# MoE token dispatch: fewer tokens per expert visit, with the visit count, the rank step and the slot table adjusted to match

A Trainium2 kernel in raw Bass, reviewed for correctness before it was run.

## The reference

~~~python
import jax
import jax.numpy as jnp
from jax import lax
import numpy as np
D_MODEL = 1024
BATCH = 1
SEQ = 256
DEPTH = 2
DEC_BATCH = 8
DEC_SEQ = 1
PAST_LEN = 2048
PAGE_SIZE = 128
D_POOL = D_MODEL // 2
N_POOL_GROUPS = 4
POOL_GROUP = D_POOL // N_POOL_GROUPS
POOL_WINDOWS = (2, 4, 8, 16)
POOL_BUF = max(POOL_WINDOWS) - 1
D_CONV = D_MODEL // 2
CONV_WIDTH = 31
CONV_BUF = CONV_WIDTH - 1
D_LRU = D_MODEL // 2
N_LRU_BLOCKS = 8
LRU_BLOCK = D_LRU // N_LRU_BLOCKS
LRU_CONV_WIDTH = 4
LRU_CONV_BUF = LRU_CONV_WIDTH - 1
LRU_C = 8.0
N_BRANCH = 3
IN_COLS = D_POOL + 2 * D_CONV + 2 * D_LRU + N_BRANCH * D_MODEL
D_FF = 2816
N_EXPERTS = 8
TOP_K = 2
D_EXPERT = 3584
N_DENSE = (DEPTH + 1) // 2
N_MOE = DEPTH // 2
ALPHA = (2.0 * DEPTH) ** 0.25
BETA = (8.0 * DEPTH) ** -0.25
LN_EPS = 1e-5
kernel_name = "hybrid_pool_conformer_rglru_decoder_step"
def layer_norm(x, g, b):
    xf = x.astype(jnp.float32)
    mu = jnp.mean(xf, axis=-1, keepdims=True)
    var = jnp.mean(jnp.square(xf - mu), axis=-1, keepdims=True)
    y = (xf - mu) * lax.rsqrt(var + LN_EPS) * g.astype(jnp.float32) + b.astype(jnp.float32)
    return y.astype(x.dtype)
def causal_depthwise_conv(u, prev, w, b):
    width = w.shape[0]
    u_ext = jnp.concatenate([prev.astype(u.dtype), u], axis=1)
    y = lax.conv_general_dilated(
        u_ext, w[:, None, :].astype(u.dtype), window_strides=(1,), padding='VALID',
        dimension_numbers=('NWC', 'WIO', 'NWC'), feature_group_count=u.shape[-1])
    return y + b, u_ext[:, u_ext.shape[1] - (width - 1):]
def pool_mixer(u, prev, start_pos, w_pool, scale):
    B, T, _ = u.shape
    u_ext = jnp.concatenate([prev.astype(u.dtype), u], axis=1)
    cs = jnp.cumsum(u_ext.astype(jnp.float32), axis=1)
    cs = jnp.concatenate([jnp.zeros((B, 1, D_POOL), jnp.float32), cs], axis=1)
    end = cs[:, POOL_BUF + 1:]
    pos = (start_pos + jnp.arange(T))[:, None]
    groups = []
    for g, w in enumerate(POOL_WINDOWS):
        sl = slice(g * POOL_GROUP, (g + 1) * POOL_GROUP)
        start = cs[:, POOL_BUF + 1 - w:POOL_BUF + 1 - w + T, sl]
        cnt = jnp.minimum(w, pos + 1).astype(jnp.float32)
        groups.append((end[..., sl] - start) / cnt)
    pooled = jnp.concatenate(groups, axis=-1) - u.astype(jnp.float32)
    pooled = pooled.astype(u.dtype).reshape(B, T, N_POOL_GROUPS, POOL_GROUP)
    mixed = jnp.einsum('btgc,gcd->btgd', pooled, w_pool).reshape(B, T, D_POOL) * scale
    return mixed, u_ext[:, T:]
def rg_lru(xc, h0, start_pos, w_a, b_a, w_x, b_x, lam):
    B, T, _ = xc.shape
    xb = xc.reshape(B, T, N_LRU_BLOCKS, LRU_BLOCK)
    r = jax.nn.sigmoid((jnp.einsum('btnc,ncd->btnd', xb, w_a).reshape(B, T, D_LRU) + b_a).astype(jnp.float32))
    i = jax.nn.sigmoid((jnp.einsum('btnc,ncd->btnd', xb, w_x).reshape(B, T, D_LRU) + b_x).astype(jnp.float32))
    log_a = -LRU_C * r * jax.nn.softplus(-lam.astype(jnp.float32))
    reset = ((start_pos + jnp.arange(T)) == 0)[None, :, None]
    mult = jnp.where(reset, 1.0, jnp.sqrt(-jnp.expm1(2.0 * log_a)))
    a = jnp.where(reset, 0.0, jnp.exp(log_a))
    bterm = mult * i * xc.astype(jnp.float32)
    bterm = bterm.at[:, 0].add(a[:, 0] * h0.astype(jnp.float32))
    def combine(left, right):
        a1, b1 = left
        a2, b2 = right
        return a1 * a2, a2 * b1 + b2
    _, h = lax.associative_scan(combine, (a, bterm), axis=1)
    return h, h[:, -1]
def swiglu(x, w_gate, w_up, w_down):
    return (jax.nn.silu(x @ w_gate) * (x @ w_up)) @ w_down
def moe_swiglu(x, router, w_gate, w_up, w_down):
    B, T, D = x.shape
    xt = x.reshape(B * T, D)
    logits = (xt @ router).astype(jnp.float32)
    top_vals, top_idx = lax.top_k(logits, TOP_K)
    gates = jax.nn.softmax(top_vals, axis=-1)
    combine = jnp.sum(jax.nn.one_hot(top_idx, N_EXPERTS, dtype=jnp.float32) * gates[..., None], axis=1)
    y = jnp.zeros((B * T, D), jnp.float32)
    for e in range(N_EXPERTS):
        y_e = swiglu(xt, w_gate[e], w_up[e], w_down[e])
        y = y + combine[:, e:e + 1] * y_e.astype(jnp.float32)
    return y.astype(x.dtype).reshape(B, T, D)
def setup_inputs(seed: int = 0) -> dict:
    key = jax.random.key(seed)
    ks = list(jax.random.split(key, 40))
    kit = iter(ks)
    def nrm(shape, scale):
        return jax.random.normal(next(kit), shape, jnp.float32) * scale
    def gain(shape):
        return 1.0 + nrm(shape, 0.05)
    x_prompt = nrm((BATCH, SEQ, D_MODEL), 1.0)
    x_sample = nrm((DEC_BATCH, DEC_SEQ, D_MODEL), 1.0)
    state_pool = nrm((DEPTH, DEC_BATCH, POOL_BUF, D_POOL), 1.0)
    state_conv = nrm((DEPTH, DEC_BATCH, CONV_BUF, D_CONV), 0.5)
    state_lru_conv = nrm((DEPTH, DEC_BATCH, LRU_CONV_BUF, D_LRU), 1.0)
    state_lru_h = nrm((DEPTH, DEC_BATCH, D_LRU), 0.5)
    w_in = nrm((DEPTH, D_MODEL, IN_COLS), D_MODEL ** -0.5)
    b_gate = nrm((DEPTH, N_BRANCH * D_MODEL), 0.02)
    w_pool = nrm((DEPTH, N_POOL_GROUPS, POOL_GROUP, POOL_GROUP), POOL_GROUP ** -0.5)
    pool_scale = gain((DEPTH, D_POOL))
    conv_w = nrm((DEPTH, CONV_WIDTH, D_CONV), CONV_WIDTH ** -0.5)
    conv_b = nrm((DEPTH, D_CONV), 0.02)
    conv_ln_g = gain((DEPTH, D_CONV))
    conv_ln_b = nrm((DEPTH, D_CONV), 0.02)
    lru_conv_w = nrm((DEPTH, LRU_CONV_WIDTH, D_LRU), LRU_CONV_WIDTH ** -0.5)
    lru_conv_b = nrm((DEPTH, D_LRU), 0.02)
    lru_wa = nrm((DEPTH, N_LRU_BLOCKS, LRU_BLOCK, LRU_BLOCK), LRU_BLOCK ** -0.5)
    lru_ba = nrm((DEPTH, D_LRU), 0.02)
    lru_wx = nrm((DEPTH, N_LRU_BLOCKS, LRU_BLOCK, LRU_BLOCK), LRU_BLOCK ** -0.5)
    lru_bx = nrm((DEPTH, D_LRU), 0.02)
    a0 = jax.random.uniform(next(kit), (DEPTH, D_LRU), jnp.float32, 0.9, 0.999)
    lru_lambda = jnp.log(a0) - jnp.log1p(-a0)
    w_br_pool = nrm((DEPTH, D_POOL, D_MODEL), D_POOL ** -0.5)
    w_br_conv = nrm((DEPTH, D_CONV, D_MODEL), D_CONV ** -0.5)
    w_br_lru = nrm((DEPTH, D_LRU, D_MODEL), D_LRU ** -0.5)
    w_out = nrm((DEPTH, D_MODEL, D_MODEL), BETA * D_MODEL ** -0.5)
    ln1_g = gain((DEPTH, D_MODEL))
    ln1_b = nrm((DEPTH, D_MODEL), 0.02)
    ln2_g = gain((DEPTH, D_MODEL))
    ln2_b = nrm((DEPTH, D_MODEL), 0.02)
    ffn_w_gate = nrm((N_DENSE, D_MODEL, D_FF), D_MODEL ** -0.5)
    ffn_w_up = nrm((N_DENSE, D_MODEL, D_FF), D_MODEL ** -0.5)
    ffn_w_down = nrm((N_DENSE, D_FF, D_MODEL), BETA * D_FF ** -0.5)
    moe_router = nrm((N_MOE, D_MODEL, N_EXPERTS), D_MODEL ** -0.5)
    moe_w_gate = nrm((N_MOE, N_EXPERTS, D_MODEL, D_EXPERT), D_MODEL ** -0.5)
    moe_w_up = nrm((N_MOE, N_EXPERTS, D_MODEL, D_EXPERT), D_MODEL ** -0.5)
    moe_w_down = nrm((N_MOE, N_EXPERTS, D_EXPERT, D_MODEL), BETA * D_EXPERT ** -0.5)
    return {
        "x_prompt": x_prompt, "x_sample": x_sample,
        "state_pool": state_pool, "state_conv": state_conv,
        "state_lru_conv": state_lru_conv, "state_lru_h": state_lru_h,
        "w_in": w_in, "b_gate": b_gate, "w_pool": w_pool, "pool_scale": pool_scale,
        "conv_w": conv_w, "conv_b": conv_b, "conv_ln_g": conv_ln_g, "conv_ln_b": conv_ln_b,
        "lru_conv_w": lru_conv_w, "lru_conv_b": lru_conv_b, "lru_wa": lru_wa, "lru_ba": lru_ba,
        "lru_wx": lru_wx, "lru_bx": lru_bx, "lru_lambda": lru_lambda,
        "w_br_pool": w_br_pool, "w_br_conv": w_br_conv, "w_br_lru": w_br_lru, "w_out": w_out,
        "ln1_g": ln1_g, "ln1_b": ln1_b, "ln2_g": ln2_g, "ln2_b": ln2_b,
        "ffn_w_gate": ffn_w_gate, "ffn_w_up": ffn_w_up, "ffn_w_down": ffn_w_down,
        "moe_router": moe_router, "moe_w_gate": moe_w_gate, "moe_w_up": moe_w_up,
        "moe_w_down": moe_w_down,
    }
def reference(x_prompt, x_sample, state_pool, state_conv, state_lru_conv, state_lru_h,
              w_in, b_gate, w_pool, pool_scale, conv_w, conv_b, conv_ln_g, conv_ln_b,
              lru_conv_w, lru_conv_b, lru_wa, lru_ba, lru_wx, lru_bx, lru_lambda,
              w_br_pool, w_br_conv, w_br_lru, w_out, ln1_g, ln1_b, ln2_g, ln2_b,
              ffn_w_gate, ffn_w_up, ffn_w_down, moe_router, moe_w_gate, moe_w_up, moe_w_down):
    def mixer(l, x, prev_pool, prev_conv, prev_lru_conv, h0, start_pos):
        B, T, _ = x.shape
        proj = jnp.einsum('btd,dc->btc', x, w_in[l])
        o1 = D_POOL
        o2 = o1 + D_CONV
        o3 = o2 + D_CONV
        o4 = o3 + D_LRU
        o5 = o4 + D_LRU
        u_pool = proj[..., :o1]
        u_val = proj[..., o1:o2]
        u_glu = proj[..., o2:o3]
        u_lru = proj[..., o3:o4]
        u_gelu = proj[..., o4:o5]
        u_gate = proj[..., o5:]
        y_a, new_pool = pool_mixer(u_pool, prev_pool, start_pos, w_pool[l], pool_scale[l])
        y_a = y_a @ w_br_pool[l]
        glu = u_val * jax.nn.sigmoid(u_glu)
        c, new_conv = causal_depthwise_conv(glu, prev_conv, conv_w[l], conv_b[l])
        y_b = jax.nn.silu(layer_norm(c, conv_ln_g[l], conv_ln_b[l])) @ w_br_conv[l]
        xc, new_lru_conv = causal_depthwise_conv(u_lru, prev_lru_conv, lru_conv_w[l], lru_conv_b[l])
        h, h_last = rg_lru(xc, h0, start_pos, lru_wa[l], lru_ba[l], lru_wx[l], lru_bx[l], lru_lambda[l])
        y_c = (h.astype(x.dtype) * jax.nn.gelu(u_gelu)) @ w_br_lru[l]
        gates = jax.nn.sigmoid((u_gate + b_gate[l]).astype(jnp.float32)).astype(x.dtype)
        gates = gates.reshape(B, T, N_BRANCH, D_MODEL)
        merged = gates[:, :, 0] * y_a + gates[:, :, 1] * y_b + gates[:, :, 2] * y_c
        return merged @ w_out[l], new_pool, new_conv, new_lru_conv, h_last.astype(h0.dtype)
    def trunk(x, prev_pool, prev_conv, prev_lru_conv, h0, start_pos):
        pools, convs, lconvs, hs = [], [], [], []
        for l in range(DEPTH):
            m, sp, sc, slc, sh = mixer(l, x, prev_pool[l], prev_conv[l], prev_lru_conv[l], h0[l], start_pos)
            pools.append(sp)
            convs.append(sc)
            lconvs.append(slc)
            hs.append(sh)
            x = layer_norm(ALPHA * x + m, ln1_g[l], ln1_b[l])
            if l % 2 == 0:
                f = swiglu(x, ffn_w_gate[l // 2], ffn_w_up[l // 2], ffn_w_down[l // 2])
            else:
                f = moe_swiglu(x, moe_router[l // 2], moe_w_gate[l // 2], moe_w_up[l // 2], moe_w_down[l // 2])
            x = layer_norm(ALPHA * x + f, ln2_g[l], ln2_b[l])
        return x, jnp.stack(pools), jnp.stack(convs), jnp.stack(lconvs), jnp.stack(hs)
    nb = x_prompt.shape[0]
    dt = x_prompt.dtype
    y_prompt, pool_p, conv_p, lconv_p, h_p = trunk(
        x_prompt,
        jnp.zeros((DEPTH, nb, POOL_BUF, D_POOL), dt),
        jnp.zeros((DEPTH, nb, CONV_BUF, D_CONV), dt),
        jnp.zeros((DEPTH, nb, LRU_CONV_BUF, D_LRU), dt),
        jnp.zeros((DEPTH, nb, D_LRU), state_lru_h.dtype),
        0)
    y_sample, pool_s, conv_s, lconv_s, h_s = trunk(
        x_sample, state_pool, state_conv, state_lru_conv, state_lru_h, PAST_LEN)
    return (y_prompt, y_sample, pool_p, conv_p, lconv_p, h_p, pool_s, conv_s, lconv_s, h_s)
_drawn_inputs = setup_inputs
def setup_inputs(seed=0):
    import zlib
    import numpy as np
    out = dict(_drawn_inputs(seed))
    spreads = {}
    factors = {'b_gate': 8.0,
     'pool_scale': 2.925,
     'conv_b': 5.454,
     'conv_ln_g': 3.665,
     'conv_ln_b': 7.371,
     'lru_ba': 8.0,
     'lru_bx': 7.777}
    for name, (base, spread) in spreads.items():
        noise = np.random.default_rng([zlib.crc32(name.encode()), seed]).standard_normal(out[name].shape)
        drawn = base * np.exp(spread * noise) if base else spread * noise
        out[name] = jnp.asarray(drawn.astype(out[name].dtype))
    for name, factor in factors.items():
        out[name] = (out[name] * factor).astype(out[name].dtype)
    return out
~~~

## The kernel before

This version passed the check below.

Parts that the change does not touch are left out, as marked.

~~~python
from contextlib import ExitStack
import concourse.bass as bass
from concourse import mybir
P = 128
D = 1024
KT = D // P
TP, NS_ = 256, 8
T = TP + NS_
L = 2
C4 = 4
DB = C4 * P
CW, LW, PW = 31, 4, 16
WINDOWS = (2, 4, 8, 16)
IN_COLS = DB * 5 + 3 * D
D_FF, D_EX, NE = 2816, 3584, 8
ALPHA = (2.0 * L) ** 0.25
EPS = 1e-5
WS = 64.0
CAP = 128
SLOTS = 3
PIECE = 4096
AHEAD = 2
# ... lines 23 to 25 left out
ALU = mybir.AluOpType
ACT = mybir.ActivationFunctionType
X = mybir.AxisListType.X
VEC_B = ["pool_scale", "conv_b", "conv_ln_g", "conv_ln_b", "lru_conv_b", "lru_ba", "lru_bx", "lru_lambda"]
NR = len(VEC_B) + CW + LW
VEC_D = ["ln1_g", "ln1_b", "ln2_g", "ln2_b"]
NQ = 3 + len(VEC_D)
C_ID, C_IO, C_TR, C_IC, C_IX, C_ALL = 0, P, P + CAP, 2 * P + CAP, 2 * P + CAP + 64, 2 * P + CAP + 72
IN_ORDER = [("glu", 2), ("val", 1), ("lru", 3), ("pool", 0), ("gelu", 4),
# ... lines 35 to 37 left out
MIX = len(IN_ORDER)
NF = D_FF // P
FG = [4] * (NF // 4) + ([NF % 4] if NF % 4 else [])
DG = [8, 8, NF - 16]
FFN = 2 * len(FG) + 2 * len(DG)
PRE = 2 * MIX + FFN
NC = D_EX // 512
VISIT = 3 * NC
# ... lines 46 to 55 left out
def psum_plan():
    used = [0] * 8
    place = {}
    turn = [0]
    def put(name, bank=None):
        if bank is None:
            bank = turn[0] % 8
            turn[0] += 1
# ... lines 64 to 124 left out
PER_VISIT = [4, 4, 4, 4, 1, 1, 5, 6]
def trunk_kernel(nc, A, O):
    place, base = psum_plan()
    order = visit_order()
    with ExitStack() as ctx:
        def sb(name, shape, dt=F32):
            return ctx.enter_context(nc.sbuf_tensor(name, shape, dt))
        def sem(name):
            return ctx.enter_context(nc.semaphore(name))
# ... lines 134 to 151 left out
        ident = consts[:, C_ID:C_ID + P]
        iota = consts[:, C_IO:C_IO + CAP]
        tri = consts[:, C_TR:C_TR + P]
        inv_cnt = consts[:, C_IC:C_IC + 64].rearrange("p (g w) -> p g w", g=4)
        idx_w = consts[:, C_IX:C_IX + NE]
        ones = sb("ones", [P, P])
        ones_d = sb("ones_d", [P, P])
# ... lines 159 to 166 left out
        stat = sb("stat", [P, 3, T])
        w_rt = sb("w_rt", [P, KT, NE])
        visits_i = sb("visits_i", [P, 1], I32)
        route = sb("route", [P, 12, 3, NE])
        route1 = sb("route1", [P, 8, 3])
        rank = sb("rank", [P, 3, NE])
        gate_split = sb("gate_split", [P, 3, NE, 2], F16)
        gate_slot = sb("gate_slot", [P, 1])
        ident16 = sb("ident16", [P, P], F16)
        ARENA = 12600
        arena = sb("arena", [P, ARENA])
        at = [0]
        def carve(shape, dt=F32, start=None):
            n = 1
            for s in shape:
                n *= s
            words = n if dt == F32 else (n + 1) // 2
            o = at[0] if start is None else start
            at[0] = o + words
            assert at[0] <= ARENA
# ... lines 187 to 226 left out
        xtl = carve([3, D], F16)
        xgh = carve([KT, CAP], F16)
        xgl = carve([KT, CAP], F16)
        silu_e = carve([2, 512])
        h_e = carve([2, 512])
# ... lines 232 to 234 left out
        yl = carve([D], F16)
        onehot = carve([3, CAP], F16)
        onehot_t = carve([T], F16)
        gsel = carve([3, 2], F16)
        y_rows = carve([3, D])
        ps = ctx.enter_context(nc.psum_tensor("ps", [P, 8, 512], F32))
# ... lines 241 to 246 left out
        S = {n: sem(n) for n in names}
# ... lines 248 to 282 left out
        def piece_done(eng, n):
            last = last_tile[n]
            if last is None:
                eng.wait_ge(S["down_used"], down_no[n])
            else:
# ... lines 288 to 340 left out
        for half in range(2):
            for g in range(len(DG)):
                n = MIX + 2 * len(FG) + half * len(DG) + g
                last_tile[n] = ("fd", 4 * half + 3) if g == len(DG) - 1 else None
                if g < len(DG) - 1:
                    down_no[n] = len(down_no) + 1
# ... lines 347 to 349 left out
        def _(sp):
# ... lines 351 to 359 left out
            def visit(v):
                e = v % NE
                for m in range(VISIT):
                    n = PRE + m
                    sp.wait_ge(S["lo_done"], v * VISIT + (n - SLOTS + 1))
                    load(*visit_piece(bass.ds(e, 1), m), n % SLOTS)
            with sp.Fori(0, NE) as v:
                visit(v)
            sp.wait_ge(S["visits_ready"], 1)
            nv = sp.value_load(visits_i[0:1, 0:1], min_val=NE, max_val=3 * NE)
            with sp.If(nv > NE):
                with sp.Fori(NE, nv) as v:
                    visit(v)
            sp.nop()
# ... lines 374 to 432 left out
        def _(pe):
# ... lines 434 to 458 left out
            for l in range(L):
                R = 4 * (CW - 1)
# ... lines 461 to 467 left out
                R = NS_ * (PW - 1)
# ... lines 469 to 600 left out
            for i in range(3):
                n = P if i < 2 else NS_
                for k in range(KT):
                    t = mm(bank("logits")[0:n, i * NE:(i + 1) * NE], x[:, k, i * P:i * P + n], w_rt[:, k, :],
                           start=(k == 0), stop=(k == KT - 1))
            t.then_inc(full_of("logits"), 1)
# ... lines 607 to 620 left out
            for i in range(3):
                n = P if i < 2 else NS_
                for q in range(i):
                    mm(rk[0:n, i * NE:(i + 1) * NE], ones[:, 0:n], mask[:, q, :], start=(q == 0), stop=False)
                mm(rk[0:n, i * NE:(i + 1) * NE], tri[0:n, 0:n], mask[0:n, i, :], start=(i == 0), stop=True)
            for i in range(3):
                n = P if i < 2 else NS_
                t = mm(rk[:, 3 * NE:4 * NE], ones[0:n, :], mask[0:n, i, :], start=(i == 0), stop=(i == 2))
            t.then_inc(full_of("ranks"), 1)
            def gather(v, in_loop):
                pe.wait_ge(S["onehot_ready"], v + 1)
                for part, rows, banks in (("gath_hi", xth, (6, 7)), ("gath_lo", xtl, (1, 3))):
                    for h, b in enumerate(banks):
                        if in_loop is None:
                            empty(pe, (part, h))
                        else:
                            pe.wait_ge(*in_visit(bank_free, b, in_loop, PER_VISIT[b] - 2))
                        for k in range(4):
                            for i in range(3):
                                t = mm(ps[:, b, k * CAP:(k + 1) * CAP],
                                       rows[:, i, (4 * h + k) * P:(4 * h + k + 1) * P],
                                       onehot[:, i, :], start=(i == 0), stop=(i == 2))
# ... lines 643 to 652 left out
            for i in range(3):
                for h in range(2):
                    read_out(pe, ("xtok", i, h))
            gather(0, None)
            pe.wait_ge(S["visits_ready"], 1)
            nv = pe.value_load(visits_i[0:1, 0:1], min_val=NE, max_val=3 * NE)
            with pe.Fori(0, nv) as v:
                def slot_of(m):
                    return (PRE + m) % SLOTS
                def gate_up(c):
# ... lines 663 to 665 left out
                    for kind in "gu":
# ... lines 667 to 670 left out
                        for j in range(4):
                            for k in range(KT):
                                t = mm3(ps[:, b, j * CAP:(j + 1) * CAP], wh(slot_of(m), k, j * P, (j + 1) * P, 512),
                                        wl(slot_of(m), k, j * P, (j + 1) * P, 512), xgh[:, k, :], xgl[:, k, :],
                                        k == 0, k == KT - 1)
# ... lines 676 to 739 left out
        def _(act):
# ... lines 741 to 921 left out
            act.wait_ge(S["gd_ready"], 1)
            fn(route1[:, 4, :], route1[:, 3, :], ACT.Sigmoid)
            fn(route1[:, 5, :], route1[:, 3, :], ACT.Sigmoid, scale=-1.0).then_inc(S["gs_ready"], 1)
            def gather_hi(v, wait):
                for h in range(2):
# ... lines 927 to 936 left out
            act.wait_ge(S["visits_ready"], 1)
            nv = act.value_load(visits_i[0:1, 0:1], min_val=NE, max_val=3 * NE)
            def visit_done(m):
                kind, c = order[m % VISIT]
# ... lines 941 to 982 left out
        def _(dve):
            V = nc.vector
            own = Steps(dve, S["dve"])
            def lo(n):
# ... lines 987 to 991 left out
                V.scalar_tensor_tensor(w_lo[:, sl, 0:tiles * width], stage[:, sl, 0:tiles * width], WS,
                                       w_hi[:, sl, 0:tiles * width], ALU.mult, ALU.subtract).then_inc(S["lo_done"], 1)
            def norm(q, mean, msq, scale, split):
                if mean[0] == "tail":
# ... lines 996 to 1004 left out
                dve.wait_ge(S["m2_ready"], q + 1)
                V.tensor_tensor(stat[:, 1, :], sq, stat[:, 0, :], ALU.subtract).then_inc(read[1][0], 1)
                dve.wait_ge(*read[1])
                V.tensor_scalar(stat[:, 1, :], stat[:, 1, :], 0.0, EPS * scale * scale, ALU.max,
                                ALU.add).then_inc(S["var_ready"], 1)
                for j in range(KT):
                    t = V.tensor_tensor(z[:, j, :], z[:, j, :], mu, ALU.subtract)
                t.then_inc(read[0][0], 1)
                dve.wait_ge(S["std_ready"], q + 1)
# ... lines 1014 to 1017 left out
                if split:
                    for j in range(KT):
                        dve.wait_ge(S["x_hi"], (q + 1) * KT + j + 1)
                        V.tensor_tensor(xl[:, j, :], x[:, j, :], xh[:, j, :], ALU.subtract).then_inc(S["x_split"], 1)
            V.memset(ones[:], 1.0)
            V.memset(ones_d[:], 1.0 / D)
            own.did(V.memset(ones_b[:], 1.0 / DB))
            for k in range(KT):
                n = ("xT", k)
                dve.wait_ge(S["x_hi"], k + 1)
                V.tensor_tensor(xl[:, k, :], bank(n)[:, 0:T], xh[:, k, :], ALU.subtract).then_inc(free_of(n), 1)
            lo(0)
            for l in range(L):
# ... lines 1031 to 1061 left out
            dve.wait_ge(S["sp_exp"], 1)
            own.then(V.tensor_scalar(spt[:, 2], spt[:, 1], 2.0, None, ALU.add))
            own.then(V.reciprocal(spt[:, 3], spt[:, 2]))
            own.then(V.tensor_tensor(spt[:, 2], spt[:, 1], spt[:, 3], ALU.mult))
            own.then(V.tensor_tensor(spt[:, 3], spt[:, 2], spt[:, 2], ALU.mult))
            own.then(V.tensor_scalar(spt[:, 4], spt[:, 3], 1.0 / 15, 1.0 / 13, ALU.mult, ALU.add))
            for k in (11, 9, 7, 5, 3, 1):
                own.then(V.tensor_tensor(spt[:, 4], spt[:, 4], spt[:, 3], ALU.mult))
                own.then(V.tensor_scalar(spt[:, 4], spt[:, 4], 1.0 / k, None, ALU.add))
            own.then(V.tensor_tensor(spt[:, 4], spt[:, 4], spt[:, 2], ALU.mult))
            own.then(V.tensor_scalar(spt[:, 5], lam, -1.0, 0.0, ALU.mult, ALU.max))
            own.then(V.scalar_tensor_tensor(spt[:, 3], spt[:, 4], 2.0, spt[:, 5], ALU.mult, ALU.add))
            V.tensor_scalar(sp4[:, :, :], spt[:, 3], 4.0, None, ALU.mult).then_inc(S["sp_done"], 1)
            for l in range(L):
                b0 = mixer_piece(l)
# ... lines 1077 to 1089 left out
                def window_conv(win, taps, width, out, bias, done):
                    for j in range(C4):
                        w = taps(l, j, 0, width).unsqueeze(1).to_broadcast([P, NS_, width])
                        own.then(V.tensor_tensor(prod[:, :, 0:width], win[:, l, j, :, :], w, ALU.mult))
                        own.then(V.tensor_reduce(out[:, j, TP:T], prod[:, :, 0:width], X, ALU.add))
                        V.tensor_scalar(out[:, j, TP:T], out[:, j, TP:T], vec(bias, l, j), None,
                                        ALU.add).then_inc(S[done], 1)
                def merge(s, done):
# ... lines 1098 to 1116 left out
                for s, what in enumerate(IN_ORDER):
# ... lines 1118 to 1137 left out
                                if k == 0:
                                    read_out(dve, ("mix", l, s, j))
                                    i = V.tensor_scalar(xc[:, j, 0:TP], src, lru_tap(l, j, k), vec("lru_conv_b", l, j),
                                                        ALU.mult, ALU.add)
                                else:
                                    own.after(tap_at[j])
                                    i = V.scalar_tensor_tensor(xc[:, j, 0:TP], src, lru_tap(l, j, k),
                                                               xc[:, j, 0:TP], ALU.mult, ALU.add)
                                tap_at[j] = own.did(i)
                        window_conv(lru_s, lru_tap, LW, xc, "lru_conv_b", "xc_ready")
                        conv_taps(0, 3)
                    if s == 3:
                        conv_taps(3, 10)
                    if s == 4:
                        for j in range(C4):
                            read_out(dve, ("mix", l, 3, j))
                            src, w = upool[:, j, :], 1
                            E_ = PW - 1 + TP
                            while w < WINDOWS[j]:
                                dst = wsum[:, (w.bit_length() - 1) % 2, :]
                                lo_ = 2 * w - 1
                                own.then(V.tensor_tensor(dst[:, lo_:E_], src[:, lo_:E_], src[:, lo_ - w:E_ - w],
                                                         ALU.add))
                                src, w = dst, 2 * w
                            own.then(V.scalar_tensor_tensor(pooled[:, j, 0:TP], src[:, PW - 1:], 1.0 / w,
                                                            upool[:, j, PW - 1:], ALU.mult, ALU.subtract))
                            o2 = wsum[:, w.bit_length() % 2, 0:PW]
                            own.then(V.tensor_tensor(o2, src[:, PW - 1:2 * PW - 1], inv_cnt[:, j, :], ALU.mult))
                            own.then(V.tensor_tensor(pooled[:, j, 0:PW], o2, upool[:, j, PW - 1:2 * PW - 1],
                                                     ALU.subtract))
                            own.then(V.tensor_reduce(pooled[:, j, TP:T], pool_s[:, l, j, :, PW - w:PW], X, ALU.add))
                            V.scalar_tensor_tensor(pooled[:, j, TP:T], pooled[:, j, TP:T], 1.0 / w,
                                                   pool_s[:, l, j, :, PW - 1], ALU.mult,
                                                   ALU.subtract).then_inc(S["pooled_ready"], 1)
                        conv_taps(10, 13)
                    if s == 5:
                        conv_taps(13, 19)
                    if s == 6:
                        for j in range(C4):
                            read_out(dve, ("pm", l, j))
                            V.tensor_tensor(brl[:, j, :], y_pool[:, j, :], brh[:, j, :],
                                            ALU.subtract).then_inc(S["br_ready"], 1)
                        dve.wait_ge(S["tanh_ready"], (l + 1) * C4)
                        dve.wait_ge(S["packed"], 8 * l + 4)
                        own.then(V.tensor_scalar(rq, rt, 1.0, None, ALU.add))
                        n = own.did(V.reciprocal(rq, rq))
                        own.after(n)
                        V.tensor_scalar(a_lru, rq, 2.0, -1.0, ALU.mult, ALU.add).then_inc(S["q_ready"], 1)
                        dve.wait_ge(S["q_ready"], l + 1)
                        own.did(V.memset(a_lru[:, :, 0:1], 0.0))
                        own.then(V.tensor_tensor(ig, ig, xc, ALU.mult))
                        dve.wait_ge(S["root_ready"], l + 1)
                        own.then(V.tensor_tensor(rq, rq, rt, ALU.mult))
                        own.then(V.memset(rq[:, :, 0:1], 0.5))
                        own.then(V.scalar_tensor_tensor(ig, ig, 2.0, rq, ALU.mult, ALU.mult))
                    if s == 7:
                        merge(s, None)
                        dve.wait_ge(S["packed"], 8 * l + 6)
                        for j in range(C4):
                            V.tensor_tensor_scan(hseq[:, j, 0:TP], a_lru[:, j, 0:TP], ig[:, j, 0:TP], 0.0, ALU.mult,
                                                 ALU.add)
                        own.then(V.tensor_tensor(a_lru[:, :, TP:T], a_lru[:, :, TP:T], h0_s[:, l, :, :], ALU.mult))
                        V.tensor_tensor(hseq[:, :, TP:T], a_lru[:, :, TP:T], ig[:, :, TP:T],
                                        ALU.add).then_inc(S["h_ready"], 1)
                        dve.wait_ge(S["h_ready"], l + 1)
                        for j in range(C4):
                            read_out(dve, ("mix", l, 4, j))
                        V.tensor_tensor(rq, hseq, gelu, ALU.mult).then_inc(S["hg_ready"], 1)
                        conv_taps(19, 23)
                    if s == 8:
                        for j in range(C4):
                            dve.wait_ge(S["br_hi"], 2 * l * C4 + j + 1)
                            V.tensor_tensor(brl[:, j, :], rq[:, j, :], brh[:, j, :],
                                            ALU.subtract).then_inc(S["br_ready"], 1)
                        conv_taps(23, 28)
                    if s == 9:
                        conv_taps(28, CW)
                        window_conv(win_s, conv_tap, CW, conv, "conv_b", "conv_done")
                    if s == 10:
                        merge(s, "merge_done")
                    if s == 12:
                        filled(dve, ("cmean", l))
                        filled(dve, ("csq", l))
                        dve.wait_ge(S["cm2_ready"], l + 1)
                        mu = bank(("cmean", l))[:, 0:T]
                        V.tensor_tensor(stat[:, 1, :], bank(("csq", l))[:, 0:T], stat[:, 0, :],
                                        ALU.subtract).then_inc(free_of(("csq", l)), 1)
                        read_out(dve, ("csq", l))
                        V.tensor_scalar(stat[:, 1, :], stat[:, 1, :], 0.0, EPS, ALU.max, ALU.add
                                        ).then_inc(S["cvar_ready"], 1)
                        for j in range(C4):
                            t = V.tensor_tensor(conv[:, j, :], conv[:, j, :], mu, ALU.subtract)
                        t.then_inc(free_of(("cmean", l)), 1)
                        dve.wait_ge(S["cstd_ready"], l + 1)
                        read_out(dve, ("cmean", l))
                        own.then(V.reciprocal(stat[:, 0, :], stat[:, 2, :]))
                        for j in range(C4):
                            V.tensor_tensor(conv[:, j, :], conv[:, j, :], stat[:, 0, :],
                                            ALU.mult).then_inc(S["cv_ready"], 1)
                        for j in range(C4):
                            dve.wait_ge(S["br_hi"], (2 * l + 1) * C4 + j + 1)
                            V.tensor_tensor(brl[:, j, :], conv_sq[:, j, :], brh[:, j, :],
                                            ALU.subtract).then_inc(S["br_ready"], 1)
                    if s == 13:
                        merge(s, "mg_ready")
                        for d in range(KT):
                            dve.wait_ge(S["mg_hi"], l * KT + d + 1)
                            V.tensor_tensor(xl[:, d, :], merged[:, d, :], xh[:, d, :],
                                            ALU.subtract).then_inc(S["mg_split"], 1)
                    if kind == "out":
                        for j in range(4):
                            name = ("mix", l, s, j)
                            d = what[1] * 4 + j
                            filled(dve, name)
                            V.scalar_tensor_tensor(z[:, d, :], x[:, d, :], WS * ALPHA, bank(name)[:, 0:T], ALU.mult,
                                                   ALU.add).then_inc(free_of(name), 1)
                norm(2 * l, ("mean1", l), ("msq1", l), WS, l == 0)
                if l == 0:
                    n = MIX
                    f = 0
                    for g, nf in enumerate(FG):
                        lo(n + AHEAD)
                        lo(n + 1 + AHEAD)
                        for j in range(nf):
                            fg, fu = ("fg", g, j), ("fu", g, j)
                            read_out(dve, fg)
                            if g:
                                dve.wait_ge(S["f_split"], f - 4 + j + 1)
                            filled(dve, fu)
                            V.scalar_tensor_tensor(h_d[:, j, :], bank(fu)[:, 0:T], 1 / WS, silu_d[:, j, :], ALU.mult,
                                                   ALU.mult).then_inc(free_of(fu), 1)
                        for j in range(nf):
                            dve.wait_ge(S["f_hi"], f + j + 1)
                            V.tensor_tensor(hdl[:, f + j, :], h_d[:, j, :], hdh[:, f + j, :],
                                            ALU.subtract).then_inc(S["f_split"], 1)
                        n += 2
                        f += nf
                    for half in range(2):
                        for g in range(len(DG)):
                            lo(n + AHEAD)
                            n += 1
                        for j in range(4 * half, 4 * half + 4):
                            name = ("fd", j)
                            filled(dve, name)
                            V.scalar_tensor_tensor(z[:, j, :], x[:, j, :], WS * ALPHA, bank(name)[:, 0:T], ALU.mult,
                                                   ALU.add).then_inc(free_of(name), 1)
                    norm(1, ("mean2", 0), ("msq2", 0), WS, True)
            own.did(V.memset(yh[:, :], 0.0))
            own.did(V.memset(yl[:, :], 0.0))
            own.did(V.memset(onehot_t, 0.0))
            own.did(V.memset(gate_slot[:, :], 0.0))
            own.did(V.memset(xtl[:, 2, :], 0.0))
            V.memset(xth[:, 2, :], 0.0).then_inc(S["rows_zeroed"], 1)
            V.memset(gsel[:, :, :], 0.0).then_inc(S["e_split"], 1)
            lg = route[:, 1]
            own.then(V.memset(lg, 0.0))
            filled(dve, "logits")
            own.did(V.tensor_copy(lg[:, 0:2, :], bank("logits")[:, 0:2 * NE].rearrange("p (i e) -> p i e", i=2)))
            V.tensor_copy(lg[0:NS_, 2, :], bank("logits")[0:NS_, 2 * NE:3 * NE]).then_inc(free_of("logits"), 1)
            read_out(dve, "logits")
            big = [P, 3, NE]
            def largest(src, sel, m):
                own.then(V.tensor_reduce(m, src, X, ALU.max))
                own.then(V.tensor_tensor(route[:, 8], src, m.unsqueeze(2).to_broadcast(big), ALU.is_equal))
                own.then(V.tensor_tensor(route[:, 8], route[:, 8], idx_w.unsqueeze(1).to_broadcast(big), ALU.mult))
                own.then(V.tensor_reduce(route1[:, 7, :], route[:, 8], X, ALU.max))
                own.then(V.tensor_tensor(sel, route[:, 8], route1[:, 7, :].unsqueeze(2).to_broadcast(big),
                                         ALU.is_equal))
            largest(lg, route[:, 2], route1[:, 0, :])
            own.then(V.scalar_tensor_tensor(route[:, 3], route[:, 2], -1e30, lg, ALU.mult, ALU.add))
            largest(route[:, 3], route[:, 4], route1[:, 1, :])
            V.tensor_tensor(route[:, 0], route[:, 2], route[:, 4], ALU.add).then_inc(S["mask_ready"], 1)
            V.tensor_tensor(route1[:, 3, :], route1[:, 0, :], route1[:, 1, :], ALU.subtract).then_inc(S["gd_ready"], 1)
            dve.wait_ge(S["gs_ready"], 1)
            own.then(V.tensor_tensor(route[:, 5], route[:, 2], route1[:, 4, :].unsqueeze(2).to_broadcast(big), ALU.mult))
            own.then(V.tensor_tensor(route[:, 6], route[:, 4], route1[:, 5, :].unsqueeze(2).to_broadcast(big), ALU.mult))
            own.then(V.tensor_tensor(route[:, 7], route[:, 5], route[:, 6], ALU.add))
            own.then(V.tensor_copy(gate_split[:, :, :, 0], route[:, 7]))
            own.did(V.tensor_tensor(gate_split[:, :, :, 1], route[:, 7], gate_split[:, :, :, 0], ALU.subtract))
            dve.wait_ge(S["mask_ready"], 1)
            own.then(V.memset(rank[:, :, :], -1.0))
            filled(dve, "ranks")
            rk = bank("ranks")
            own.did(V.tensor_tensor(route[:, 9, 0:2, :], rk[:, 0:2 * NE].rearrange("p (i e) -> p i e", i=2),
                                    route[:, 0, 0:2, :], ALU.mult))
            own.then(V.tensor_tensor(route[0:NS_, 9, 2, :], rk[0:NS_, 2 * NE:3 * NE], route[0:NS_, 0, 2, :], ALU.mult))
            own.did(V.tensor_scalar(rank[:, 0:2, :], route[:, 9, 0:2, :], 1.0, None, ALU.subtract))
            own.then(V.tensor_scalar(rank[0:NS_, 2, :], route[0:NS_, 9, 2, :], 1.0, None, ALU.subtract))
            V.tensor_reduce(route1[:, 6, 0:1], rk[:, 3 * NE:4 * NE], X, ALU.max).then_inc(free_of("ranks"), 1)
            read_out(dve, "ranks")
            own.then(V.tensor_scalar(route1[:, 6, 1:2], route1[:, 6, 0:1], float(CAP), float(NE), ALU.is_gt, ALU.mult))
            own.then(V.tensor_scalar(route1[:, 6, 2:3], route1[:, 6, 0:1], float(2 * CAP), float(NE), ALU.is_gt,
                                     ALU.mult))
            own.then(V.tensor_tensor(route1[:, 6, 1:2], route1[:, 6, 1:2], route1[:, 6, 2:3], ALU.add))
            V.tensor_scalar(visits_i[:, :], route1[:, 6, 1:2], float(NE), None, ALU.add).then_inc(S["visits_ready"], 1)
            for i in range(3):
                n = P if i < 2 else NS_
                for h in range(2):
                    name = ("xtok", i, h)
                    q = 2 * i + h + 1
                    dve.wait_ge(S["xt_hi"], q)
                    V.tensor_tensor(xtl[0:n, i, h * 512:(h + 1) * 512], bank(name)[0:n, :],
                                    xth[0:n, i, h * 512:(h + 1) * 512], ALU.subtract).then_inc(free_of(name), 1)
            def select(v, col):
                dve.wait_ge(S["rank_next"], v)
                for i in range(3):
                    V.tensor_scalar(onehot[:, i, :], iota, rank[:, i, col], None, ALU.is_equal)
                t = V.tensor_copy(gsel, gate_split[:, :, col, :])
                t.then_inc(S["onehot_ready"], 1)
                dve.wait_ge(S["onehot_ready"], v + 1)
                V.tensor_scalar(rank[:, :, col], rank[:, :, col], float(CAP), None, ALU.subtract
                                ).then_inc(S["rank_next"], 1)
            def gather_lo(wait):
                for h in range(2):
                    b = 1 + 2 * h
                    wait(dve, "gath_lo", h, b)
                    V.tensor_copy(xgl[:, 4 * h:4 * h + 4, :], ps[:, b, :].rearrange("p (k c) -> p k c", k=4)
                                  ).then_inc(bank_free[b], 1)
            def y_lo(v):
                for h in range(2):
                    dve.wait_ge(S["y_hi"], 2 * v + (h + 1))
                    V.scalar_tensor_tensor(yl[:, h * 512:(h + 1) * 512], ps[:, 4 + h, :], gate_slot[:, 0:1],
                                           yh[:, h * 512:(h + 1) * 512], ALU.mult, ALU.subtract
                                           ).then_inc(bank_free[4 + h], 1)
            select(0, slice(0, 1))
            for j in range(KT):
                n = own.did(V.tensor_scalar(z[:, j, :], x[:, j, :], WS * ALPHA, None, ALU.mult))
            for h in range(2):
                empty(dve, ("y_init", h))
                V.memset(ps[:, 4 + h, :], 0.0).then_inc(bank_full[4 + h], 1)
            own.after(n)
            gather_lo(lambda e, part, h, b: filled(e, (part, h)))
            nv = dve.value_load(visits_i[0:1, 0:1], min_val=NE, max_val=3 * NE)
            def scatter_add(v):
                for d in range(KT):
                    b = 6 + d % 2
                    dve.wait_ge(*in_visit(bank_full, b, v, d // 2))
                    t = V.tensor_tensor(z[:, d, :], z[:, d, :], ps[:, b, 0:T], ALU.add)
                    t.then_inc(bank_free[b], 1)
            with dve.Fori(0, nv) as v:
                def lo_v(m):
                    if m >= VISIT:
                        return
                    n = PRE + m
                    dve.wait_ge(S["hi_done"], v * VISIT + (n + 1))
                    V.scalar_tensor_tensor(w_lo[:, n % SLOTS, :], stage[:, n % SLOTS, :], WS, w_hi[:, n % SLOTS, :],
                                           ALU.mult, ALU.subtract).then_inc(S["lo_done"], 1)
                lo_v(0)
                lo_v(1)
                y_lo(v)
                for m, (kind, c) in enumerate(order):
                    lo_v(m + AHEAD)
                    if kind == "u":
                        b = 2 + c % 2
                        dve.wait_ge(*in_visit(bank_free, b - 2, v, c // 2))
                        dve.wait_ge(*in_visit(bank_full, b, v, c // 2))
                        dve.wait_ge(S["e_split"], v * NC + max(c, 1))
                        V.scalar_tensor_tensor(h_e[:, c % 2, :], ps[:, b, :], 1 / WS, silu_e[:, c % 2, :], ALU.mult,
                                               ALU.mult).then_inc(bank_free[b], 1)
                        dve.wait_ge(S["e_hi"], v * NC + (c + 1))
                        V.tensor_tensor(hl[:, c % 2, :], h_e[:, c % 2, :], hh[:, c % 2, :],
                                        ALU.subtract).then_inc(S["e_split"], 1)
                        if c == 0:
                            scatter_add(v)
                        if c == 1:
                            dve.wait_ge(*in_visit(bank_full, 7, v, 4))
                            V.tensor_copy(onehot_t, ps[:, 7, :].bitcast(F16)[:, 0:T])
                            V.tensor_reduce(gate_slot[:, 0:1], ps[:, 7, 256:258], X, ALU.add
                                            ).then_inc(bank_free[7], 1)
                    if kind == "d" and c == 3:
                        select(v + 1, bass.ds((v + 1) % NE, 1))
                gather_lo(lambda e, part, h, b: e.wait_ge(*in_visit(bank_full, b, v, PER_VISIT[b] - 1)))
            y_lo(nv)
            scatter_add(nv)
            norm(3, ("tail", 0, nv), None, WS, False)
def constants():
    import numpy as np
    c = np.zeros((P, C_ALL), np.float32)
    c[:, C_ID:C_ID + P] = np.eye(P)
    c[:, C_IO:C_IO + CAP] = np.arange(CAP)
    c[:, C_TR:C_TR + P] = np.triu(np.ones((P, P)))
    for g, w in enumerate(WINDOWS):
        c[:, C_IC + g * PW:C_IC + (g + 1) * PW] = 1.0 / np.minimum(w, np.arange(PW) + 1)
    c[:, C_IX:C_IX + NE] = NE - np.arange(NE)
    return c
_INS = ["x_prompt", "x_sample", "state_pool", "state_conv", "state_lru_conv", "state_lru_h", "w_in", "b_gate",
        "w_pool", "pool_scale", "conv_w", "conv_b", "conv_ln_g", "conv_ln_b", "lru_conv_w", "lru_conv_b", "lru_wa",
        "lru_ba", "lru_wx", "lru_bx", "lru_lambda", "w_br_pool", "w_br_conv", "w_br_lru", "w_out", "ln1_g", "ln1_b",
        "ln2_g", "ln2_b", "ffn_w_gate", "ffn_w_up", "ffn_w_down", "moe_router", "moe_w_gate", "moe_w_up",
        "moe_w_down"]
_OUTS = {"y_prompt": (1, TP, D), "y_sample": (NS_, 1, D), "pool_p": (L, 1, PW - 1, DB), "conv_p": (L, 1, CW - 1, DB),
         "lconv_p": (L, 1, LW - 1, DB), "h_p": (L, 1, DB), "pool_s": (L, NS_, PW - 1, DB),
         "conv_s": (L, NS_, CW - 1, DB), "lconv_s": (L, NS_, LW - 1, DB), "h_s": (L, NS_, DB)}
def kernel(**inputs):
    import numpy as np
    import concourse.bacc as bacc
    from concourse.bass_utils import run_bass_kernel_spmd
    nc = bacc.Bacc("TRN2", target_bir_lowering=False, num_devices=1)
    arrays, ins, outs = {}, {}, {}
    for name in _INS:
        arrays[f"in_{name}"] = np.ascontiguousarray(inputs[name])
        ins[name] = nc.dram_tensor(f"in_{name}", arrays[f"in_{name}"].shape, F32, kind="ExternalInput").ap()
    arrays["in_consts"] = constants()
    ins["consts"] = nc.dram_tensor("in_consts", (P, C_ALL), F32, kind="ExternalInput").ap()
    for name, shape in _OUTS.items():
        outs[name] = nc.dram_tensor(f"out_{name}", shape, F32, kind="ExternalOutput").ap()
    trunk_kernel(nc, ins, outs)
    r = run_bass_kernel_spmd(nc, [arrays], core_ids=[0])
    return tuple(r.results[0][f"out_{name}"] for name in _OUTS)
~~~

## The change

Each expert visit is to take at most 64 tokens instead of 128, so that an expert with more than 64 tokens is served in a second or third round. The visit count now grows by `NE` when the largest load exceeds 64 and again when it exceeds 128, and `select` lowers the ranks by 64 after each visit. The tiles stay 128 slots wide. The upper 64 entries of the `iota` row get a negative filler so that no token lands in those slots.

~~~diff
--- before.py
+++ after.py
@@ -1324,10 +1324,10 @@
             own.did(V.tensor_scalar(rank[:, 0:2, :], route[:, 9, 0:2, :], 1.0, None, ALU.subtract))
             own.then(V.tensor_scalar(rank[0:NS_, 2, :], route[0:NS_, 9, 2, :], 1.0, None, ALU.subtract))
             V.tensor_reduce(route1[:, 6, 0:1], rk[:, 3 * NE:4 * NE], X, ALU.max).then_inc(free_of("ranks"), 1)
             read_out(dve, "ranks")
-            own.then(V.tensor_scalar(route1[:, 6, 1:2], route1[:, 6, 0:1], float(CAP), float(NE), ALU.is_gt, ALU.mult))
-            own.then(V.tensor_scalar(route1[:, 6, 2:3], route1[:, 6, 0:1], float(2 * CAP), float(NE), ALU.is_gt,
+            own.then(V.tensor_scalar(route1[:, 6, 1:2], route1[:, 6, 0:1], 64.0, float(NE), ALU.is_gt, ALU.mult))
+            own.then(V.tensor_scalar(route1[:, 6, 2:3], route1[:, 6, 0:1], 128.0, float(NE), ALU.is_gt,
                                      ALU.mult))
             own.then(V.tensor_tensor(route1[:, 6, 1:2], route1[:, 6, 1:2], route1[:, 6, 2:3], ALU.add))
             V.tensor_scalar(visits_i[:, :], route1[:, 6, 1:2], float(NE), None, ALU.add).then_inc(S["visits_ready"], 1)
             for i in range(3):
@@ -1344,9 +1344,9 @@
                     V.tensor_scalar(onehot[:, i, :], iota, rank[:, i, col], None, ALU.is_equal)
                 t = V.tensor_copy(gsel, gate_split[:, :, col, :])
                 t.then_inc(S["onehot_ready"], 1)
                 dve.wait_ge(S["onehot_ready"], v + 1)
-                V.tensor_scalar(rank[:, :, col], rank[:, :, col], float(CAP), None, ALU.subtract
+                V.tensor_scalar(rank[:, :, col], rank[:, :, col], 64.0, None, ALU.subtract
                                 ).then_inc(S["rank_next"], 1)
             def gather_lo(wait):
                 for h in range(2):
                     b = 1 + 2 * h
@@ -1413,9 +1413,9 @@
 def constants():
     import numpy as np
     c = np.zeros((P, C_ALL), np.float32)
     c[:, C_ID:C_ID + P] = np.eye(P)
-    c[:, C_IO:C_IO + CAP] = np.arange(CAP)
+    c[:, C_IO:C_IO + CAP] = np.where(np.arange(CAP) < 64, np.arange(CAP), -5.0)
     c[:, C_TR:C_TR + P] = np.triu(np.ones((P, P)))
     for g, w in enumerate(WINDOWS):
         c[:, C_IC + g * PW:C_IC + (g + 1) * PW] = 1.0 / np.minimum(w, np.arange(PW) + 1)
     c[:, C_IX:C_IX + NE] = NE - np.arange(NE)
~~~

## The check

The check is the build for the chip, then a run in the instruction-level simulator with its race detector on. The run must end, and the outputs must be finite and agree with the reference within bounds. The ways it can end:

A. it passes
B. a data race: two accesses to the same memory (SBUF, PSUM or DRAM) that nothing orders, a PSUM bank conflict among them
C. a semaphore race: a wait that different increments can meet, or an increment or clear that is not ordered with a wait and can change what the wait sees
D. deadlock or hang: instructions wait on each other for ever, whether the build finds the cycle, the simulator stops, or the run times out
E. NaN or inf turns up in an output or on the way
F. wrong values: finite, but they differ from the reference by more than the check allows
G. a read of memory that was never written or still holds another tile's data, or an access out of bounds
H. the build refuses the kernel: no space, an operand or instruction that the hardware rules do not allow, or a check of the builder such as low-precision accumulation
I. the chip stops the program with an error

## The review, before the run

**What the change turns on.** There are 264 tokens with two experts each, so 528 assignments over 8 experts, a mean of 66. Some expert therefore holds at least 66 tokens. `route1[:, 6, 0:1]` exceeds 64 on any input, and `visits_i` is at least 16. Rounds with `v >= NE` always run now, so they need tracing.

**Loop and semaphore counts.**
- SP runs `Fori(0, NE)`, then `Fori(NE, nv)` under `If(nv > NE)`. PE and DVE run `Fori(0, nv)` with the same `nv`, and `visits_ready` guards the load of `visits_i` on SP, PE and ACT.
- Visit waits are linear in `v`, such as `v * VISIT + (n + 1)`. `VISIT` is 21, a multiple of `SLOTS`, so the ring slot for piece `m` is the same on every visit. Trip 8 has the same shape as trip 1.
- `nv` is 16 or 24, inside `max_val=3 * NE`. The extra `select(nv, ...)` at the end existed before.
- No instruction, buffer, bank or wait was added. Only immediates and a constant row differ, so build refusals and new races are unlikely.

**`select` ordering.** The rank decrement waits on `onehot_ready` at `v + 1`, which the last of the in-order reads increments. The next `select` waits on `rank_next`. This part is safe and unchanged.

**Capacity.** Three rounds of 64 serve 192 tokens, against 264 possible. A load above 192 would drop tokens. With a mean of 66 that is improbable here, though it is a lost guarantee.

**Rank values against the slot table.** This is the place that deserves the least trust. A slot is chosen by exact equality:

`V.tensor_scalar(onehot[:, i, :], iota, rank[:, i, col], None, ALU.is_equal)`

The table is now 0..63 followed by 64 copies of -5.0. Ranks start at 0..count-1 for routed tokens and -1 for the others. Each visit to the expert subtracts 64.
- Round 0: ranks are at least -1, so nothing equals -5. Tokens 0..63 land in their slots, which is correct.
- Round 1: unrouted rows are at -65, and ranks 64..127 become 0..63 as wanted. Tokens already served become -64..-1, and that range contains -5. The token of rank 59 has 59 - 64 = -5 and matches all 64 filler columns, 64..127.
- Round 2, if it runs: rank 123 has 123 - 128 = -5 and does the same.

All of these are small integers, exact in the fp32 arithmetic that the Trainium skill's VectorE page gives for this engine. The equality therefore holds exactly.

The old table, 0..127, had no negative entry, so an already served token could never match. A filler below every reachable rank, or any positive value that no live rank can hold, would have kept that property.

**Consequence.** For an expert with at least 60 tokens, round 1 gathers the rank-59 token into 64 extra slots. `gsel` still holds its gate, so the gate gathered through the one-hot is nonzero in each of them, and `y_lo` scales those rows by `gate_slot`. The scatter through `onehot_t` then sums all 64 copies into that token's column of `z`. The token receives 65 times its expert output instead of once.

The final layer norm rescales the column, but the expert term now dominates `WS * ALPHA * x`, so the direction of the row is wrong by order one. The expert with at least 66 tokens guarantees one such row, and several experts near the mean of 66 probably add more. The affected rows lie late in the prompt, in `y_prompt`.

**Finiteness and memory.** Copies of a valid token give ordinary values in the fp16 splits, and the sums are fp32. No NaN is expected. All 128 columns of `onehot` are written each time, so there is no unwritten read.

Chances: A 2%, B 1%, C 1%, D 2%, E 1%, F 92%, G 0%, H 1%, I 0%.

Forecast: F

## The result

The version gave wrong values.

~~~text
output 0 (1, 256, 1024): relative error 1.493e-01 (under 2e-2 is asked for); farthest at (0, 125, 3): 2.920344591140747 for -1.7096121311187744
output 1 (8, 1, 1024): relative error 8.607e-07 (under 2e-2 is asked for); farthest at (0, 0, 289): 0.604597806930542 for 0.6046023368835449
output 2 (2, 1, 15, 512): relative error 6.479e-07 (under 2e-2 is asked for); farthest at (1, 0, 12, 25): 2.5213396549224854 for 2.521343231201172
output 3 (2, 1, 30, 512): relative error 8.063e-07 (under 2e-2 is asked for); farthest at (1, 0, 11, 250): -0.4381083548069 for -0.43810349702835083
output 4 (2, 1, 3, 512): relative error 7.488e-07 (under 2e-2 is asked for); farthest at (1, 0, 0, 454): -0.2398151010274887 for -0.23981142044067383
output 5 (2, 1, 512): relative error 2.037e-06 (under 2e-2 is asked for); farthest at (1, 0, 331): 0.6837040781974792 for 0.6836937665939331
output 6 (2, 8, 15, 512): relative error 1.750e-07 (under 2e-2 is asked for); farthest at (1, 0, 14, 143): -0.1989613175392151 for -0.1989566683769226
output 7 (2, 8, 30, 512): relative error 1.480e-07 (under 2e-2 is asked for); farthest at (1, 0, 29, 498): -1.262266993522644 for -1.2622700929641724
output 8 (2, 8, 3, 512): relative error 3.878e-07 (under 2e-2 is asked for); farthest at (1, 0, 2, 270): 0.05112272500991821 for 0.051126688718795776
output 9 (2, 8, 512): relative error 1.015e-06 (under 2e-2 is asked for); farthest at (0, 5, 154): 1.615757942199707 for 1.615751028060913
~~~

## The repair

A later version passed the same check. Against the failing version:

~~~diff
--- before.py
+++ after.py
@@ -1408,19 +1408,19 @@
                         select(v + 1, bass.ds((v + 1) % NE, 1))
                 gather_lo(lambda e, part, h, b: e.wait_ge(*in_visit(bank_full, b, v, PER_VISIT[b] - 1)))
             y_lo(nv)
             scatter_add(nv)
             norm(3, ("tail", 0, nv), None, WS, False)
 def constants():
     import numpy as np
     c = np.zeros((P, C_ALL), np.float32)
     c[:, C_ID:C_ID + P] = np.eye(P)
-    c[:, C_IO:C_IO + CAP] = np.where(np.arange(CAP) < 64, np.arange(CAP), -5.0)
+    c[:, C_IO:C_IO + CAP] = np.where(np.arange(CAP) < 64, np.arange(CAP), -5.5)
     c[:, C_TR:C_TR + P] = np.triu(np.ones((P, P)))
     for g, w in enumerate(WINDOWS):
         c[:, C_IC + g * PW:C_IC + (g + 1) * PW] = 1.0 / np.minimum(w, np.arange(PW) + 1)
     c[:, C_IX:C_IX + NE] = NE - np.arange(NE)
     return c
 _INS = ["x_prompt", "x_sample", "state_pool", "state_conv", "state_lru_conv", "state_lru_h", "w_in", "b_gate",
         "w_pool", "pool_scale", "conv_w", "conv_b", "conv_ln_g", "conv_ln_b", "lru_conv_w", "lru_conv_b", "lru_wa",
         "lru_ba", "lru_wx", "lru_bx", "lru_lambda", "w_br_pool", "w_br_conv", "w_br_lru", "w_out", "ln1_g", "ln1_b",
         "ln2_g", "ln2_b", "ffn_w_gate", "ffn_w_up", "ffn_w_down", "moe_router", "moe_w_gate", "moe_w_up",
~~~

## Why

**The fault.** A routed token gets a slot by exact equality:

`V.tensor_scalar(onehot[:, i, :], iota, rank[:, i, col], None, ALU.is_equal)`

The change lowers the ranks of the visited expert by 64 after each visit and fills the upper half of the slot table with a number that those lowered ranks can hold:

`c[:, C_IO:C_IO + CAP] = np.where(np.arange(CAP) < 64, np.arange(CAP), -5.0)`

**The arithmetic.** The 264 tokens make 528 assignments over 8 experts, so some expert has at least 66. The test against 64.0 therefore always fires, `visits_i` is 16 or 24, and every expert is visited at least twice.

- First visit to an expert: ranks are 0 upward for its tokens and -1 for the others. None is -5, so ranks 0 to 63 take slots 0 to 63, which is right.
- Second visit: ranks 64 to 127 have become 0 to 63 and are placed rightly. Ranks 0 to 63 have become -64 to -1, and rank 59 is now 59 - 64 = -5. It equals all 64 fillers in columns 64 to 127.
- Third visit, if `nv` is 24: rank 123 is at 123 - 128 = -5 and matches in the same way.

Tokens not routed to the expert stand at -1, -65 and -129, which never match.

By the lines printed, the row of rank 59 is then gathered into 64 extra slots and scaled by its own gate. Those copies are added into its column of `z`: 65 shares of the expert's output where one is due. The last layer norm rescales the row but cannot restore its direction.

**The message.** Outputs 2 to 9 are mixer states, made before the MoE, and agree to about 2e-06 or better. Only `y_prompt` is wrong, with finite entries of ordinary size, such as 2.92 for -1.71, as a layer-normed row with the wrong direction would give. `y_sample` is right, so no duplicated token fell among the eight sample rows.

If the relative error is a norm over the whole output, 1.493e-01 squared times 256 rows is about 5.7 squared row errors. A layer-normed row can be off by at most about twice its own length, so at least two rows must be wrong.

**The repair.** One number changes, -5.0 to -5.5. Ranks are counts less 1 and less multiples of 64, hence whole numbers, so a filler with a half equals none of them on any visit. Columns 64 to 127 of `onehot` stay zero. This removes the collision for every load, so it cures the fault and does not merely hide it.

The repair leaves alone the thresholds 64.0 and 128.0, the rank step of 64.0 and all visit and semaphore lines. They take a served rank to -5, but with a filler that no rank equals they needed no change to pass.

**Not settled.** The routing is not printed, so the number of duplicated tokens, the loads and whether `nv` was 16 or 24 are unknown. Three rounds of 64 still cover at most 192 tokens per expert, in the repaired version too. Its pass shows only that the tested input suffered no visible loss from that.

## On a chip

Yes, the same wrong rows would be expected on a chip, with no error raised, because the collision lies in the code's own numbers and not in timing. The Trainium skill's VectorE page says that engine computes in fp32, where -5 equals -5 exactly; a run on a chip is not shown.

## The review in hindsight

The forecast was right, cause and letter. The deciding step was to work out that more than one round always runs and then to follow the ranks of tokens already served: "Tokens already served become -64..-1, and that range contains -5."

One side remark does not hold. The review wrote that "The affected rows lie late in the prompt", taking it that loads lie near the mean of 66. The tool puts the farthest entry at token 125. If that row is a rank-59 duplicate, its expert took 60 of the first 126 tokens, almost twice the even share.

The same assumption stands behind calling a load above 192 "improbable". Nothing in the printed code balances the router, so the place of the rows should have been left open; the other remark was hedged, and no run shown contradicts it. Neither affected the verdict.

## What to carry to other kernels

When a table uses a filler to mean "no match" under an equality test, list every value the other side can take on every trip of the loop, including entries that have already been served. Choose a filler that side can never hold, such as a half when it counts in whole numbers and the compared dtype holds that half exactly. When a change turns a seldom-used later round into one that always runs, trace that round with real numbers and do not rely on the first.
